# A change to a kernel

A Trainium2 kernel in Tile. Each change is traced through the code before it is run; then its result is given, and at the end why.

## The inputs

From the reference program:

~~~python
D_MODEL = 1024
BATCH = 1
SEQ = 256
DEPTH = 1
RET_HEADS = 4
RET_DK = 256
RET_DV = 512
RET_CHUNK = 128
RET_QK_W = RET_HEADS * RET_DK
RET_V_W = RET_HEADS * RET_DV
ATT_GROUPS = ((128, 1), (512, 4), (2048, 16))
N_ATT_GROUPS = len(ATT_GROUPS)
ATT_HEADS_PER_GROUP = 4
ATT_HEAD_DIM = 128
ATT_GROUP_W = ATT_HEADS_PER_GROUP * ATT_HEAD_DIM
N_ATT_HEADS = N_ATT_GROUPS * ATT_HEADS_PER_GROUP
REL_BUCKETS = 32
REL_MAX_DIST = 2048
D_FF = 4 * D_MODEL
N_BRANCHES = 2
RMS_EPS = 1e-6
GN_EPS = 1e-5
ROPE_BASE = 10000.0
IN_SIZES = ([RET_QK_W, RET_QK_W, RET_V_W, RET_V_W]
            + [ATT_GROUP_W] * (3 * N_ATT_GROUPS)
            + [D_MODEL] * N_BRANCHES)
IN_COLS = sum(IN_SIZES)
IN_OFFSETS = [sum(IN_SIZES[:i + 1]) for i in range(len(IN_SIZES) - 1)]
DEPTH_2 = 2
MLA_HEADS = 8
MLA_NOPE = 64
MLA_ROPE = 32
MLA_V = 64
MLA_Q_RANK = 256
MLA_KV_RANK = 128
Q_BLOCK = 128
POS_MAX_OFFSET = 4096
MLSTM_HEADS = 4
MLSTM_DH = 64
MLSTM_CHUNK = 64
M_INIT = -1e30
TOP_K = 2
def setup_inputs(seed=0):
    out = dict(first_inputs(seed))
    for name, value in second_inputs(seed + 1).items():
        if name != "x":
            out[name + "_2"] = value
    return out
def setup_inputs(seed=0):
    import zlib
    import numpy as np
    out = dict(_drawn_inputs(seed))
    spreads = {}
    factors = {'norm1_g': 3.435,
     'ret_gn_g': 5.767,
     'ret_gn_b': 5.675,
     'norm2_g': 2.747,
     'mla_q_norm_2': 8.0,
     'mla_kv_norm_2': 8.0,
     'mlstm_norm_2': 8.0,
     'ssd_conv_b_2': 8.0,
     'ssd_d_2': 8.0,
     'ssd_norm_2': 6.902,
     'router_group_b_2': 8.0,
     'router_expert_b_2': 7.161}
    for name, (base, spread) in spreads.items():
        noise = np.random.default_rng([zlib.crc32(name.encode()), seed]).standard_normal(out[name].shape)
        drawn = base * np.exp(spread * noise) if base else spread * noise
        out[name] = __import__('jax').numpy.asarray(drawn.astype(out[name].dtype))
    for name, factor in factors.items():
        out[name] = (out[name] * factor).astype(out[name].dtype)
    return out
~~~

## The kernel

This version passes the check below. Parts that the changes do not touch are left out, as marked.

~~~python
import itertools
import math
from contextlib import ExitStack, nullcontext
import numpy as np
import concourse.bass as bass
import concourse.tile as tile
from concourse import mybir
F32 = mybir.dt.float32
F32R = mybir.dt.float32r
I32 = mybir.dt.int32
AF = mybir.ActivationFunctionType
OP = mybir.AluOpType
AX = mybir.AxisListType
PSUM = bass.MemoryType.PSUM
DRAM = bass.MemoryType.DRAM
D = 1024
T = 256
KB = D // 128
# ... lines 19 to 61 left out
def backwards(ap):
    a = [list(e) for e in ap.ap]
# ... lines 64 to 66 left out
class Kern:
    BANKS = {"mm": "X", "acc": "X", "A": "A", "y": "A", "B": "B", "gu": "B"}
    def __init__(self, tc, ctx, I, out):
        self.tc, self.nc, self.I, self.out = tc, tc.nc, I, out
        self.ctx = ctx
        self.cp = ctx.enter_context(tc.tile_pool(name="cp", bufs=1))
        self.ring = ctx.enter_context(tc.tile_pool(name="ring", bufs=3))
        self.xp = ctx.enter_context(tc.tile_pool(name="xp", bufs=2))
        self.sm = ctx.enter_context(tc.tile_pool(name="sm", bufs=4))
# ... lines 76 to 79 left out
        self.gate = self.mark = None
    def psum(self, on=True):
# ... lines 82 to 88 left out
    def ps(self, *shape, tag="sm"):
        tag = next(self.turns) if tag == "sm" else self.BANKS[tag]
        return self.pp.tile(list(shape), F32, name=self.nm("ps"), tag=tag, bufs=4 if tag == "X" else 2)
# ... lines 92 to 94 left out
    def small(self, *shape, tag="s", bufs=None, dt=F32):
        bufs = bufs or (16 if tag in ("s1", "s2", "s4") else 8)
        return self.sm.tile(list(shape), dt, name=self.nm(tag), tag=tag, bufs=bufs)
    def wraw(self, parts, nkb, n, pool=None, tag="raw", bufs=None, tile=None):
# ... lines 99 to 106 left out
    def wsplit(self, raw, pool=None, wtag="w", bufs=None, later=False):
# ... lines 108 to 122 left out
    def wchunks(self, w, k0, k1, cols, free=None, **own):
        n = sum(c[1] for c in cols)
        step = CH // n
        for kb in range(k0, k1, step):
            m = min(step, k1 - kb)
            parts, o = [], 0
            for src, width in cols:
                parts.append((w[kb * 128 : (kb + m) * 128, src : src + width].rearrange("(k p) n -> p k n", p=128), o))
                o += width
            self.gate = self.mark if free is not None and (kb - k0) // step >= free else None
            hi, lo = self.early.pop(0) if self.early else self.wsplit(self.wraw(parts, m, n), **own)
            self.gate = None
            for j in range(m):
                yield kb + j, hi[:, j, :], lo[:, j, :]
# ... lines 137 to 141 left out
    def proj_nat(self, xT, w, cols, k0=0, k1=KB, tag="mm", apart=False, free=None):
# ... lines 143 to 148 left out
        if apart:
            chunks = list(chunks)
# ... lines 151 to 170 left out
    def proj_wide(self, xT, w, kbs, acc, xk0=0, first=True, last=True, hold=0, after=None, behind=False):
        held = []
# ... lines 173 to 175 left out
        for i, kb in enumerate(kbs):
            self.gate = self.mark if behind else None
            h, l = self.wsplit(self.wraw([(w[kb * 128 : kb * 128 + 128, 0:D].unsqueeze(1), 0)], 1, D))
# ... lines 179 to 185 left out
        for t in range(2 if held else 0):
# ... lines 187 to 189 left out
            if after:
                after(t)
    def held_wide(self, xT, w, kbs, acc, xk0=0):
        held = [self.wsplit(self.wraw([(w[kb * 128 : kb * 128 + 128, 0:D].unsqueeze(1), 0)], 1, D)) for kb in kbs]
        def run(t, c, some=range(len(kbs))):
# ... lines 195 to 199 left out
    def opening(self, l):
# ... lines 201 to 205 left out
        def load(i):
            p, k0, k1 = chunks[i]
            parts, o = [], 0
            for src, width in cols[p]:
                parts.append((w2[k0 * 128 : k1 * 128, src : src + width].rearrange("(k p) n -> p k n", p=128), o))
# ... lines 211 to 222 left out
    def rsqrt(self, dst, src, scale, eps):
        w = 1
        for d in src.shape[1:]:
            w *= d
        t = self.small(*src.shape, tag=f"rsq{w}", bufs=3)
        self.nc.gpsimd.tensor_scalar(t, src, scale, eps, op0=OP.mult, op1=OP.add)
        self.nc.gpsimd.tensor_tensor(dst, t, self.mhalf[:, :w] if len(src.shape) == 2 else
                                     self.mhalf[:, :w].rearrange("p (a b) -> p a b", a=src.shape[1]), op=OP.pow)
    def split_to(self, hi, lo, src):
        return self.nc.scalar.activation(hi, src, AF.Copy), self.nc.vector.tensor_sub(lo, src, hi)
    def transposed(self, x, t, xT, tag="sm"):
# ... lines 234 to 239 left out
        if t == 0:
            self.mark = i[1:]
    def new_T(self, name, dt=F32R):
        return [self.xp.tile([128, KB, 256], dt, name=self.nm(name), tag="xt", bufs=2) for _ in range(2)]
    def new_x(self, name):
        return self.xp.tile([128, 2, D], F32, name=self.nm(name), tag="xn", bufs=2)
    def row(self, pool, ap, n, tag, bufs=1, eng=None):
# ... lines 247 to 249 left out
    def setup(self):
        nc, I = self.nc, self.I
# ... lines 252 to 258 left out
        self.rank = self.cp.tile([128, 4], F32, name="rank")
# ... lines 260 to 266 left out
    def setup_rest(self):
# ... lines 268 to 271 left out
        for g in range(4):
            nc.gpsimd.memset(self.rank[:, g : g + 1], 4.0 - g)
            nc.gpsimd.memset(self.gbase[:, g : g + 1], 128.0 * g)
    def load_cols(self, dst, src, n, tag="sm"):
        nc = self.nc
        r = self.ring.tile([128, CH], F32, name=self.nm("raw"), tag="raw", bufs=RAW_BUFS)[:, :128]
        nc.sync.dma_start(r[:n], src)
# ... lines 279 to 281 left out
    def first(self, done, after):
        nc, I, tc = self.nc, self.I, self.tc
        V, S, G, PE, SY = nc.vector, nc.scalar, nc.gpsimd, nc.tensor, nc.sync
# ... lines 285 to 294 left out
        th = self.small(128, 8, tag="s8")
# ... lines 296 to 301 left out
        def ada_acc(cols, n, rows=8):
            wv = w_ada.rearrange("(p k) n -> p k n", k=8)
            acc = phase.tile([128, 512], F32, name=self.nm("ada"), tag="ada", bufs=2)[:, :n]
            step = CH // n
            raws = []
            for k0 in range(0, 8, step):
                parts, o = [], 0
                for src, width in cols:
                    parts.append((wv[:, k0 : k0 + step, src : src + width], o))
                    o += width
                raw = self.wraw(parts, step, n, pool=phase, tag="araw", bufs=ADA_BUFS if phase is pr else 2)
                raws += [raw[:, k] for k in range(step)]
            def sums():
                for k in range(rows):
# ... lines 316 to 319 left out
                    yield
            return acc, sums(), raws
        mod = self.cp.tile([128, 32], F32, name="mod")
        def ada_cols(which, kb, n, rows=8):
            base = which * 3 * D
            acc, sums, raws = ada_acc([(base + kb * 128, n * 128), (base + D + kb * 128, n * 128)], 2 * n * 128, rows)
            def rest():
# ... lines 327 to 337 left out
            return sums, rest
        gd = self.dp.tile([2, D], F32, name="gate_rows")
        def ada_row(which, j):
            base = (2 + 3 * which) * D + j * 512
            b = phase.tile([1, 512], F32, name=self.nm("arow"), tag="rt" if phase is pr else "arow", bufs=1)
            SY.dma_start(b, I["b_ada"][base : base + 512].unsqueeze(0))
# ... lines 344 to 350 left out
        def ada_block(kb):
            sums, rest = ada_cols(1, kb, 2)
            for _ in sums:
                pass
            rest()
# ... lines 356 to 362 left out
        ssq, rstd = self.small(128, 2, tag="s2"), self.small(128, 2, tag="s2")
# ... lines 364 to 373 left out
        def step(g, n=1):
            for _ in range(n):
                next(g, None)
        with tc.manual_schedule():
# ... lines 378 to 386 left out
            sums, rest = ada_cols(0, 0, len(START[0]), 8 - ADA_PE[0])
            step(sums, 8)
# ... lines 389 to 403 left out
            rest()
            def activations(kb, sums):
# ... lines 406 to 408 left out
                step(sums)
# ... lines 410 to 421 left out
            for i, g in enumerate(START):
                if i:
                    old, qk = qk, split_qk(g[0])
                    rest()
# ... lines 426 to 429 left out
                if i + 1 < len(START):
                    n = START[i + 1]
                    sums, rest = ada_cols(0, n[0], len(n), 8 - ADA_PE[i + 1])
# ... lines 433 to 436 left out
                if raws:
                    queries(g[0], *qk, (1,))
                    qk = self.wsplit(raws[0])
                    step(sums)
# ... lines 441 to 444 left out
                step(sums, 8)
# ... lines 446 to 476 left out
        rT, late = None, None
        for h in range(RET_H):
# ... lines 479 to 503 left out
            if late:
                ret_out(*late)
                late = None
# ... lines 507 to 513 left out
            rs = self.small(128, 2, tag="s2")
# ... lines 515 to 520 left out
            for t in range(2):
                V.tensor_scalar(y[:, t], o[t], mv[:, t, 0:1], rs[:, t : t + 1], op0=OP.subtract, op1=OP.mult)
# ... lines 523 to 535 left out
            if h % 2 == 1:
                late = (rT, (h - 1) * 4)
# ... lines 538 to 554 left out
        ret_out(*late)
        pr_.close()
        pt_ = ExitStack()
        pt = pt_.enter_context(tc.tile_pool(name="pt", bufs=2))
        phase = pt
        o_all, mx_all, den_all = [], [], []
        for g in range(ATT_G):
# ... lines 562 to 575 left out
            mx = pt.tile([128, 4, 2], F32, name=self.nm("mx"), tag="mx", bufs=3)
# ... lines 577 to 579 left out
            for h in range(4):
# ... lines 581 to 584 left out
                V.tensor_tensor_reduce(s[:, 0:256], p[:, 0:256], TB[:, h, :], 1.0, -1e30, OP.add, OP.max, mx[:, h, 1:2])
                V.tensor_tensor_reduce(s[:, 256:384], p[:, 256:384], TB[:, h, 128:256], 1.0, -1e30, OP.add, OP.max, mx[:, h, 0:1])
                V.tensor_scalar(nmx[:, h], mx[:, h], -1.0, None, op0=OP.mult)
# ... lines 588 to 601 left out
            mx_all.append(mx)
# ... lines 603 to 619 left out
        M = self.small(128, 4, 2, tag="s8")
        V.tensor_max(M, mx_all[0], mx_all[1])
        V.tensor_max(M, M, mx_all[2])
        W = [self.small(128, 4, 2, tag="s8") for _ in range(3)]
        tot = self.small(128, 4, 2, tag="s8")
        for g in range(3):
# ... lines 626 to 629 left out
            else:
                tt = self.small(128, 4, 2, tag="s8")
# ... lines 632 to 669 left out
        def residual(dst, src, acc, gate, t, c, ms):
# ... lines 671 to 673 left out
            V.tensor_add(dst[:, t, cs], src[:, t, cs], tmp)
# ... lines 675 to 678 left out
        def rms(rstd, ms):
            t = self.small(128, 1, tag="s1")
            G.tensor_scalar(t, ms[:, 0:1], ms[:, 1:2], 1e-6, op0=OP.add, op1=OP.add)
            G.tensor_tensor(rstd, t, self.mhalf[:, 0:1], op=OP.pow)
        def scaling(ms):
            rstd = self.small(128, 1, tag="s1")
# ... lines 685 to 693 left out
        def modulated(t, p):
# ... lines 695 to 700 left out
            for b in range(2):
                self.mark = self.split_to(h2T[0][:, 4 * b : 4 * b + 4, ts], h2T[1][:, 4 * b : 4 * b + 4, ts], tmp[b])
# ... lines 703 to 728 left out
        self.proj_wide(mT, I["w_o"], list(range(KB - hold)), acc, last=False)
        run = self.held_wide(mT, I["w_o"], list(range(KB - hold, KB)), acc)
        ms = [self.small(128, 2, tag="s2") for _ in range(2)]
# ... lines 732 to 775 left out
        def ff2(f, hh):
            self.proj_wide(hh, I["w_ff2"], list(range(f * 4, f * 4 + 4)), acc, xk0=f * 4, first=f == 0, last=False, behind=f == 0)
# ... lines 778 to 782 left out
        run = self.held_wide(prev, I["w_ff2"], list(range(nf * 4 - 4, nf * 4)), acc, nf * 4 - 4)
        ms = [self.small(128, 2, tag="s2") for _ in range(2)]
        rstd = [self.small(128, 1, tag="s1") for _ in range(2)]
# ... lines 786 to 789 left out
        for i in range(2):
            after("weights", i)()
        with tc.manual_schedule():
# ... lines 793 to 802 left out
            done(0, x2)
            run(1, 1, range(2, 4))
            square(x2, 1, 0, ms[1])
            hi = [after("weights", i) for i in (2, 3)]
# ... lines 807 to 810 left out
            for i in range(4):
                after("product", i)
            final(1, 0)
            final(1, 1)
            for i in range(4, 6):
                after("weights", i)()
            done(1, x2)
            for i in range(4, 6):
                after("product", i)
        pm_.close()
        return x2
    def second_setup(self):
        nc, I = self.nc, self.I
        V, S, G, SY = nc.vector, nc.scalar, nc.gpsimd, nc.sync
# ... lines 825 to 837 left out
        ang = self.small(128, 2, 16, tag="s32")
        kk = self.small(128, 2, 16, tag="s32")
# ... lines 840 to 843 left out
        V.tensor_scalar(kk, kk, big, None, op0=OP.subtract)
# ... lines 845 to 862 left out
        self.gs = pc.tile([128, 2, 40], F32, name="gs")
        for l in range(2):
            for i in range(2):
                c = l * 59 + 43 + 8 * i
                V.tensor_mul(self.gw[:, l, :, i * 20 : i * 20 + 20], self.wr[:, l], p2[:, c : c + 8].unsqueeze(2).to_broadcast([128, 8, 20]))
# ... lines 868 to 870 left out
            V.tensor_copy(self.gs[:, l], p)
            V.tensor_add(self.gs[:, l, 20:40], self.gs[:, l, 20:40], self.rows[:, l, 36:56])
# ... lines 873 to 875 left out
        V = self.nc.vector
# ... lines 877 to 883 left out
    def deviation(self, ssq):
        G = self.nc.gpsimd
        rs, u = self.small(128, 1, tag="s1"), self.small(128, 1, tag="s1")
# ... lines 887 to 889 left out
    def sums(self):
        return tuple(self.small(128, 2, tag="s2") for _ in range(3))
    def layer(self, l, x, xT, rounds, track, done, first=None, after=None):
        nc, I, tc = self.nc, self.I, self.tc
        V, S, G, PE, SY = nc.vector, nc.scalar, nc.gpsimd, nc.tensor, nc.sync
# ... lines 895 to 926 left out
        gt = self.small(128, 2, 16, tag="s32")
        v16 = self.small(128, 2, 16, tag="s32")
# ... lines 929 to 946 left out
        e = self.small(128, 2, 16, tag="s32")
        z = self.small(128, 2, 16, tag="s32")
        z2 = self.small(128, 2, 16, tag="s32")
        S.activation(e, v16, AF.Abs)
        S.activation(e, e, AF.Exp, scale=-1.0)
        V.tensor_scalar(z, e, 2.0, None, op0=OP.add)
# ... lines 953 to 958 left out
        V.scalar_tensor_tensor(e, e, 1.0, z, op0=OP.add, op1=OP.mult)
        V.tensor_scalar(e, e, 2.0, None, op0=OP.mult)
        sp = pa.tile([128, 2, 16], F32, name=self.nm("sp"), tag="sp", bufs=1)
        V.scalar_tensor_tensor(sp, v16, 0.0, e, op0=OP.max, op1=OP.add)
        spv = sp.rearrange("p t (d k h) -> p t d k h", d=2, k=2)
        R = self.small(128, 2, 16, tag="s32")
# ... lines 965 to 1022 left out
        wq = [self.wsplit(self.wraw([(I["mla_w_uq"][l][kb * 128 : kb * 128 + 128].unsqueeze(1), 0)], 1, 768)) for kb in range(2)]
        conv(0, a[0])
        conv(1, a[1])
        for t in range(2):
# ... lines 1027 to 1034 left out
            co = self.rope[:, 0, t].unsqueeze(1).to_broadcast([128, 9, 16])
            si = self.rope[:, 1, t].unsqueeze(1).to_broadcast([128, 9, 16])
# ... lines 1037 to 1043 left out
        uh, ul = self.wsplit(self.wraw([(I["mla_w_ukv"][l].unsqueeze(1), 0)], 1, 1024))
# ... lines 1045 to 1059 left out
        for hp in range(4):
# ... lines 1061 to 1066 left out
            V.tensor_copy(kT[64:96], kr[64:96].unsqueeze(1).to_broadcast([32, 2, 256]))
            kTs.append(kT)
        den = pa.tile([128, 2, 8], F32, name=self.nm("den"), tag="den", bufs=1)
        def attend(hp):
# ... lines 1071 to 1078 left out
            for j in range(2):
# ... lines 1080 to 1083 left out
                mx = self.small(128, 2, tag="s2")
                V.tensor_reduce(mx, p, axis=AX.X, op=OP.max)
                V.tensor_scalar(mx, mx, -(96.0 ** -0.5), None, op0=OP.mult)
                P = pa.tile([128, 2, 256], F32, name=self.nm("P"), tag="cv")
                for t in range(2):
                    S.activation(P[:, t], p[:, t], AF.Exp, bias=mx[:, t : t + 1], scale=96.0 ** -0.5, accum_out=den[:, t, h : h + 1])
# ... lines 1090 to 1105 left out
            V.tensor_mul(H[:, :, hp * 128 : hp * 128 + 128].rearrange("p t (h c) -> p t h c", c=64), p,
                         dr.unsqueeze(3).to_broadcast([128, 2, 2, 64]))
        def decay(d, kind, h):
            m = d * 8 + kind * 4 + h
            q = self.ps(128, 256, tag="B")
            PE.matmul(q, self.sel[:, m : m + 1].to_broadcast([48, 128]), us[:, 0 if kind else 1 + d], start=True, stop=True)
# ... lines 1112 to 1116 left out
            V.scalar_tensor_tensor(L[:, 0:256], q, UC[:, full, m : m + 1], mb, op0=OP.subtract, op1=OP.max)
            V.scalar_tensor_tensor(L[:, 256:384], q[:, hs], UC[:, half, m : m + 1], mh, op0=OP.subtract, op1=OP.max)
# ... lines 1119 to 1158 left out
        def space_end(g):
            gc = slice(g * 128, g * 128 + 128)
            ssq = self.small(128, 2, tag="s2")
            rst = self.small(128, 2, tag="s2")
# ... lines 1163 to 1176 left out
        def bulk(i):
            for _ in range(2):
                if i < 4:
                    kb, hw, lw = next(qk_)
# ... lines 1181 to 1184 left out
                else:
                    kb, hw, lw = next(vo_)
# ... lines 1187 to 1217 left out
        def heads_T(b):
# ... lines 1219 to 1221 left out
            if b < 4:
                self.split_to(hT[0][:, b], hT[1][:, b], p[:, 0])
            else:
                gain = p2[:, 35 + b : 36 + b]
                S.activation(hT[0][:, b], p[:, 0], AF.Copy, scale=gain)
                V.scalar_tensor_tensor(hT[1][:, b], p[:, 0], gain, hT[0][:, b], op0=OP.mult, op1=OP.subtract)
        def memory_end(hp):
            NDv = ND[:, :, :, 2 * hp : 2 * hp + 2]
            dd = self.small(128, 2, 2, 2, tag="s8")
            dn = self.small(128, 2, 2, 2, tag="s8")
            V.scalar_tensor_tensor(dd, NDv[:, :, :, :, 64], -1.0, NDv[:, :, :, :, 64], op0=OP.mult, op1=OP.max)
            V.tensor_max(dd, dd, EM[:, :, :, 2 * hp : 2 * hp + 2])
            V.reciprocal(dn, dd)
            hh = pa.tile([128, 2, 2, 2, 64], F32, name=self.nm("hh"), tag="th")
            for t in range(2):
                V.tensor_mul(hh[:, t], NDv[:, t, :, :, 0:64], dn[:, t].unsqueeze(3).to_broadcast([128, 2, 2, 64]))
            hs = pa.tile([128, 2, 2, 64], F32, name=self.nm("hsum"), tag="hs")
            V.tensor_add(hs, hh[:, :, 0], hh[:, :, 1])
            mu = self.small(128, 2, 2, tag="s4")
            va = self.small(128, 2, 2, tag="s4")
            rs = self.small(128, 2, 2, tag="s4")
            wide = lambda a: a.unsqueeze(3).to_broadcast([128, 2, 2, 64])
            V.tensor_reduce(mu, hs, axis=AX.X, op=OP.add)
            V.tensor_scalar(mu, mu, 1.0 / 64, None, op0=OP.mult)
            V.tensor_sub(hs, hs, wide(mu))
            S.activation(hh[:, :, 0], hs, AF.Square)
            V.tensor_reduce(va, hh[:, :, 0], axis=AX.X, op=OP.add)
            self.rsqrt(rs, va, 1.0 / 64, 1e-5)
            V.tensor_mul(hs, hs, wide(rs))
            hc = slice(hp * 128, hp * 128 + 128)
            V.scalar_tensor_tensor(H[:, :, 512 + hp * 128 : 640 + hp * 128], to[:, :, hc], 1.0, hs.rearrange("p t h c -> p t (h c)"),
                                   op0=OP.add, op1=OP.mult)
        w_out = I["w_out"][l]
        acc, wides = [], [int(u[1]) for u in ORDER if u[0] == "W"]
        def wide(b):
            if not acc:
                a = [self.ps(128, 512, tag="mm") for _ in range(4)]
                acc.extend([a[c], a[2 + c]] for c in range(2))
            self.proj_wide(hT, w_out, [b], acc, first=b == wides[0], last=False)
        units = {"A": attend, "B": bulk, "S": space, "M": memory, "E": memory_end, "F": space_end, "T": heads_T, "W": wide}
        for u in ORDER[:-1]:
            units[u[0]](int(u[1]))
        lg = self.small(128, 2, 20, tag="lg", bufs=1)
        xh = self.new_T("xh")
        xh = [a.rearrange("p a b -> p (a b)").rearrange("p (t d) -> p t d", t=2) for a in xh]
        og = self.small(128, 2, 4, tag="og", bufs=1)
        gm = self.small(128, 2, tag="gm", bufs=1)
        place = self.small(128, 2, 2, tag="pl", bufs=1)
        P = self.P = self.lp.tile([128, 2, 512], F32R, name=self.nm("P"), tag="P", bufs=1)
        half = [slice(c * 512, c * 512 + 512) for c in range(2)]
        nms, rs, rTs = [], [], []
        def rows(t, c):
            if c == 0:
                nms.append(self.sums())
                rTs.append(pa.tile([128, KB, 128], F32, name=self.nm("rT"), tag=("v", "ND")[t], bufs=1))
            self.residual2(r, t, c, x, acc[c][t], *nms[t])
            p = self.ps(128, 4, 128, tag="A")
            for j in range(4):
                PE.transpose(p[:, j], r[:, t, (4 * c + j) * 128 : (4 * c + j) * 128 + 128], self.ident)
            return lambda: S.activation(rTs[t][:, 4 * c : 4 * c + 4], p, AF.Copy)
        def logits(t):
            p = self.ps(128, 20, tag="B")
            for kb in range(KB):
                PE.matmul(p, rTs[t][:, kb], self.gw[:, l, kb, 0:20], start=kb == 0, stop=kb == KB - 1)
            return p
        def squares(t, c):
            self.squares(r, t, c, acc[c][t], *nms[t])
        def deviation(t):
            rs.append(self.deviation(nms[t][2]))
        def groups(t, p, out):
            V.scalar_tensor_tensor(lg[:, t], self.gs[:, l, 0:20], nms[t][1][:, 0:1], p, op0=OP.mult, op1=OP.add)
            V.scalar_tensor_tensor(lg[:, t], lg[:, t], rs[t], self.gs[:, l, 20:40], op0=OP.mult, op1=OP.add)
            yield from self.first_max(lg[:, t, 0:4], gm[:, t : t + 1], og[:, t])
            p = self.ps(128, 4, tag="B")
            PE.matmul(p, self.stri, og[:, t], start=True, stop=t == 0)
            if t:
                PE.matmul(p, self.ones, og[:, 0], start=False, stop=True)
            out.append(p)
            V.tensor_tensor_reduce(self.small(128, 4, tag="s8"), self.gbase, og[:, t], 1.0, 0.0, OP.mult, OP.add, place[:, t, 1:2])
        def slots(t, p):
# ... lines 1302 to 1339 stand in the diff
            V.scalar_tensor_tensor(x[:, t, half[c]], x[:, t, half[c]], rs[t], ln1[1][:, c], op0=OP.mult, op1=OP.add)
            S.activation(xh[0][:, t, half[c]], x[:, t, half[c]], AF.Copy)
        def low(t, c):
            V.tensor_sub(xh[1][:, t, half[c]], x[:, t, half[c]], xh[0][:, t, half[c]])
        def step(g, n=1):
            for _ in range(n):
                next(g, None)
        def mixed(a, b, n=1):
            for _ in a:
                step(b, n)
        comb = self.small(128, 2, 16, tag="comb", bufs=1)
        ln1 = [self.row(pa, I[n][l], D, tag, eng=SY).rearrange("p (c n) -> p c n", c=2) for n, tag in (("ln1_g", "qn"), ("ln1_b", "zc"))]
        run = self.held_wide(hT, w_out, LAST, acc)
        self.early = [self.wsplit(self.wraw(*self.gate_up_chunk(l, 0, 2 * j))) for j in range(min(EARLY, HI_BUFS - len(LAST)))]
        with tc.manual_schedule():
            end = [len(LAST) - 1]
            for t in range(1 + SPREAD):
                for c in range(2):
                    run(t, c, range(end[0]))
            units[ORDER[-1][0]](int(ORDER[-1][1]))
            run(0, 0, end)
            run(0, 1, end)
            rest = end if SPREAD else range(len(LAST))
            copy = rows(0, 0)
            run(1, 0, rest)
            copy()
            copy = rows(0, 1)
            run(1, 1, rest)
            copy()
            squares(0, 0)
            squares(0, 1)
            deviation(0)
            gained(0, 0)
            copy = rows(1, 0)
            gained(0, 1)
            p0 = logits(0)
            copy()
            copy = rows(1, 1)
            squares(1, 0)
            copy()
            p1 = logits(1)
# ... lines 1381 to 1387 stand in the diff
            gained(1, 0)
            normal(0, 0)
            for _ in groups(0, p0, at):
                pass
            normal(0, 1)
            s0 = slots(0, at[0])
            mixed(g1, s0)
            step(s0, 20)
            take(0, 0, 0)
# ... lines 1397 to 1403 stand in the diff
            normal(1, 1)
            low(1, 0)
            take(1, 0, 1)
# ... lines 1407 to 1415 stand in the diff
                                  start=t == 0 and kb % 2 == 0, stop=t == 1 and kb % 2 == 1)
    def gate_up_chunk(self, l, i, k0):
        ks = slice(k0 * 128, k0 * 128 + 256)
        return [(self.I[n][l, i, ks].rearrange("(k p) n -> p k n", p=128), o) for n, o in (("w_gate", 0), ("w_up", 256))], 2, 512
    def first_max(self, src, mx, oh, find=True):
        V = self.nc.vector
        r1 = self.small(128, 1, tag="s1")
        if find:
            V.tensor_reduce(mx, src, axis=AX.X, op=OP.max)
            yield
        V.scalar_tensor_tensor(oh, src, mx, self.rank, op0=OP.is_equal, op1=OP.mult)
        yield
        V.tensor_reduce(r1, oh, axis=AX.X, op=OP.max)
        yield
        V.tensor_scalar(oh, oh, r1, None, op0=OP.is_equal)
        yield
    def select(self, P, place, rd, t):
        V = self.nc.vector
        slot = self.small(128, 1, tag="s1")
        V.tensor_scalar(slot, place[:, t, 0:1], 127.5, 1024.0, op0=OP.is_lt if rd else OP.is_gt, op1=OP.mult)
        yield
        V.scalar_tensor_tensor(slot, slot, place[:, t, 1:2], place[:, t, 0:1], op0=OP.add, op1=OP.add)
        yield
        if rd:
            V.tensor_scalar(slot, slot, -128.0 * rd, None, op0=OP.add)
        V.tensor_scalar(P[:, t], self.iota, slot, None, op0=OP.is_equal)
        yield
    def moe(self, l, x, og, comb, place, xh, xp, late, rounds, track, done, after):
        nc, I, tc = self.nc, self.I, self.tc
        V, S, G, PE, SY = nc.vector, nc.scalar, nc.gpsimd, nc.tensor, nc.sync
        p2 = self.p2[:, l * 59 : l * 59 + 59]
        P = self.P
        st_ = ExitStack()
        pa = st_.enter_context(tc.tile_pool(name=f"moe{self.nm('')}", bufs=2))
        xg = [pa.tile([128, KB, 512], F32R, name=self.nm("xg"), tag=f"xg{i}", bufs=1) for i in range(2)]
        def gathered(p, hf, i, j):
            dst = xg[i][:, 2 * j : 2 * j + 2, hf * 256 : hf * 256 + 256]
            if i and j in LO_V:
                self.mark[1] = V.tensor_copy(dst, p)
            else:
                self.mark[0] = S.activation(dst, p, AF.Copy)
        def gather(hf):
            for i in range(2):
                p = [self.ps(128, 2, 256, tag="acc") for _ in range(4)]
                for t in range(2):
                    for c in range(2):
                        self.gather(p, xh, P, hf, t, c, i)
                for j in range(4):
# ... lines 1464 to 1483 stand in the diff
                    for _ in self.select(P, place, rd, t):
                        pass
                gather(0)
            Pf = P.bitcast(F32)
            cs_ = pa.tile([128, 4, 4], F32, name=self.nm("cslot"), tag="cslot", bufs=1)
            PT = pa.tile([128, 4, 256], F32R, name=self.nm("PT"), tag="PT", bufs=1)
            acc, ys = [], {}
            spare, late_ = self.new_x("far").rearrange("p a b -> p (a b)"), []
            count, spare_turn, late_turn = itertools.count(), itertools.cycle(range(2)), itertools.cycle(range(4))
            places = itertools.cycle(["spare"] * 2 + ["far"] * FAR_BUFS + ["late"] * (4 if rounds == 1 else 0) + ["ring"] * RAW_BUFS)
            def load(parts, nkb, n):
                i = next(count)
                if self.early:
                    return self.early.pop(0)
                own = {}
                if i >= FAR:
                    place = next(places)
                    if place == "far" and i >= FAR_LAST:
                        while place == "far":
                            place = next(places)
                    if place == "far":
                        own = dict(pool=pa, tag="far", bufs=FAR_BUFS)
                    elif place == "late":
                        if not late_:
                            late_.extend(a[:, 4 * c : 4 * c + 4].rearrange("p a b -> p (a b)") for a in self.new_T("far", F32) for c in range(2))
                        own = dict(tile=late_[next(late_turn)])
                    elif place == "spare":
                        far = next(spare_turn)
                        own = dict(tile=spare[:, far * CH : far * CH + CH])
                self.gate = ends if i < FREE else None
                w = self.wsplit(self.wraw(parts, nkb, n, **own))
                self.gate = None
                return w
            def shares():
                p = self.ps(128, 4, 4, tag="y")
                for g in range(4):
                    for t in range(2):
                        PE.matmul(p[:, g], Pf[:, t, g * 128 : g * 128 + 128], comb[:, t, g * 4 : g * 4 + 4],
                                  start=g == 0 and t == 0, stop=g == 3 and t == 1)
                V.tensor_copy(cs_, p[:, :, :])
            def gate_up(i, hh):
                hT = None
                g, e = divmod(i, 4)
                gs_ = slice(g * 128, g * 128 + 128)
                pg = self.ps(128, 512, tag="gu")
                for k0 in range(0, KB, 2):
                    hi, lo = load(*self.gate_up_chunk(l, i, k0))
                    for j in range(2):
                        kb = k0 + j
                        self.mm3(pg, (xg[0][:, kb, gs_], xg[1][:, kb, gs_]), (hi[:, j], lo[:, j]), kb == 0, kb == KB - 1)
                    if k0 == 0 and i == 1:
                        shares()
                    if k0 == (2 if i == 1 else 0) and i:
                        hT = turned(hh())
                def gated():
                    th = pa.tile([128, 256], F32, name=self.nm("th"), tag="th")
                    hh = pa.tile([128, 256], F32, name=self.nm("hh"), tag="hh")
                    S.activation(th, pg[:, 0:256], AF.Silu)
                    V.scalar_tensor_tensor(hh, pg[:, 256:512], cs_[:, g, e : e + 1], th, op0=OP.mult, op1=OP.mult)
                    return hh
                if i == 0:
                    return gated, None
                hh = gated()
                return lambda: hh, hT
            def turned(hh):
                p = self.ps(128, 2, 128, tag="gu")
                for j in range(2):
                    PE.transpose(p[:, j], hh[:, j * 128 : j * 128 + 128], self.ident)
                hT = [pa.tile([128, 2, 128], F32R, name=self.nm("ehT"), tag=f"ehT{i}") for i in range(2)]
                self.split_to(hT[0], hT[1], p)
                return hT
            def down_weights(i):
                return [load([(I["w_down"][l, i, j * 128 : j * 128 + 128].unsqueeze(1), 0)], 1, D) for j in range(2)]
            def down(i, hT, w):
                g, e = divmod(i, 4)
                if e == 0:
                    ys[g] = [self.ps(128, 512, tag="y") for _ in range(2)]
                for c in range(2):
                    cs = slice(c * 512, c * 512 + 512)
                    for j in range(2):
# ... lines 1564 to 1585 left out
            def top():
                cnt = self.small(128, 1, tag="s1")
                p = self.ps(128, 4, tag="acc")
                for t in range(2):
                    PE.matmul(p, self.ones, og[:, t], start=t == 0, stop=t == 1)
                V.tensor_reduce(cnt, p, axis=AX.X, op=OP.max)
                V.tensor_max(self.count, self.count, cnt)
            hh = None
            for i in range(16):
# ... lines 1595 to 1600 left out
                if i == SECOND:
                    gather(1)
                    turned_places()
                    if track:
# ... lines 1605 to 1609 left out
            last = rd == rounds - 1
            steps = after if last and after else lambda *_: lambda: None
            sums = [self.sums() for _ in range(2)]
            half = [slice(c * 512, c * 512 + 512) for c in range(2)]
            rs = {}
            def residual(t, c):
                self.residual2(x, t, c, x, acc[c][t], *sums[t])
            def squares(t):
                for c in range(2):
                    self.squares(x, t, c, acc[c][t], *sums[t])
                rs[t] = self.deviation(sums[t][2])
            def gained(t):
                for cs in half:
                    V.scalar_tensor_tensor(x[:, t, cs], x[:, t, cs], sums[t][1][:, 0:1], ln2[0][:, cs], op0=OP.add, op1=OP.mult)
            def normal(t, parts=half):
                for cs in parts:
                    V.scalar_tensor_tensor(x[:, t, cs], x[:, t, cs], rs[t], ln2[1][:, cs], op0=OP.mult, op1=OP.add)
            for i in range(2):
                steps("weights", i)()
            with tc.manual_schedule():
                hT = turned(hh())
                for g in (1, 2):
                    scatter(g, 0)
                down(15, hT, w)
                scatter(3, 0, [0])
                scatter(1, 1)
                scatter(3, 0, [1])
                scatter(2, 1)
                scatter(3, 1)
                if last and l == 1:
                    for c in range(2):
                        residual(0, c)
                    squares(0)
                    residual(1, 0)
                    gained(0)
                    residual(1, 1)
                    squares(1)
                    normal(0)
                    done(0, x)
                    gained(1)
                    for cs in half:
                        normal(1, [cs])
                        done(1, x, cs)
                elif last:
                    for c in range(2):
                        residual(0, c)
                    squares(0)
                    residual(1, 0)
                    gained(0)
                    lo = [steps("weights", i) for i in (2, 3)]
                    normal(0)
                    residual(1, 1)
                    done(0, x)
                    squares(1)
                    for f in lo:
                        f()
                    for i in range(4):
                        steps("product", i)
                    gained(1)
                    normal(1)
                    for i in range(4, 6):
                        steps("weights", i)()
                    done(1, x)
                    for i in range(4, 6):
                        steps("product", i)
            for t in range(0 if last else 2):
                for c in range(2):
                    V.scalar_tensor_tensor(x[:, t, half[c]], acc[c][t], 1.0 / ALPHA, x[:, t, half[c]], op0=OP.mult, op1=OP.add)
        st_.close()
        return x
ALPHA = 4 ** 0.25
CH = 1024
RAW_BUFS = 6
HI_BUFS = 6
ADA_BUFS = 4
ADA_PE = (1, 1, 1, 1, 0)
FAR_BUFS = 7
FAR = 8
FAR_LAST = 48
G1_FREE = 1
FREE = 8
REST = 3
SIDE = (0, 0, 0, 1, 1, 1, 1, 1, 1, 1, 1)
# ... lines 1693 to 1698 stand in the diff
LAST = [4, 5]
def layout(inp):
    a = {k: np.asarray(v) for k, v in inp.items()}
    A = np.ascontiguousarray
    blk = lambda v: v.reshape(-1, 128)
    r = {}
    r["x"] = A(a["x"][0])
    r["c"] = A(a["c"][0])
    for n in ("w_ada", "w_in", "w_ret_out", "w_att_out", "w_o", "w_ff1", "w_ff2", "b_ada"):
        r[n] = A(a[n][0])
    r["rel_bias"] = A(a["rel_bias"])
    r["norm_f_g"] = A(a["norm_f_g"])
    b = a["b_ada"][0].reshape(6, 8, 128)
    r["p1"] = A(np.concatenate([b[0], b[1], b[3], b[4], blk(a["norm1_g"][0]), blk(a["norm2_g"][0]),
                                blk(a["ret_gn_g"][0]), blk(a["ret_gn_b"][0])]))
    rows = []
    for l in range(2):
        rows += [blk(a["mla_q_norm_2"][l]), blk(a["mla_kv_norm_2"][l]), blk(a["ssd_conv_w_2"][l]),
                 blk(a["ssd_conv_b_2"][l]), blk(a["mlstm_norm_2"][l]), blk(a["ssd_norm_2"][l]),
                 blk(a["ln1_g_2"][l]), blk(a["ln1_b_2"][l])]
    r["p2"] = A(np.concatenate(rows))
    r["positions"] = A(a["positions_2"][0])
    for n in ("w_in", "mla_w_uq", "mla_w_ukv", "w_out", "ln1_g", "ln1_b", "ln2_g", "ln2_b"):
        r[n if n in ("mla_w_uq", "mla_w_ukv", "w_out") or n[:2] == "ln" else n + "_2"] = A(a[n + "_2"])
    for n in ("w_gate", "w_up", "w_down"):
        r[n] = A(a[f"expert_{n}_2"])
    r["rows"] = A(np.concatenate([a["mlstm_gate_bias_2"].reshape(2, 16), a["ssd_dt_bias_2"].reshape(2, 8), a["ssd_a_log_2"].reshape(2, 8),
                                  a["ssd_d_2"], a["router_group_b_2"], a["router_expert_b_2"].reshape(2, 16)], 1))
    r["w_router"] = A(np.concatenate([a["router_group_w_2"], a["router_expert_w_2"].transpose(0, 2, 1, 3).reshape(2, D, 16)], 2))
    r.update(host_constants())
    return r
def build(tc, I, out, part=0):
    nc = tc.nc
    with ExitStack() as ctx:
        k = Kern(tc, ctx, I, out)
        tile_ = lambda ap, t: ap[t * 128 : t * 128 + 128]
        put = lambda dst: lambda t, x, cs=slice(0, D): nc.sync.dma_start(tile_(dst, t)[:, cs], x[:, t, cs])
        if part == 1:
            k.first(put(out), lambda *_: lambda: None)
            k.psum(False)
            return
        keep = k.dp.tile([T, D], F32, name="keep")
        nxt = {}
        def turn(tag):
            def f(t, x):
                if t == 0:
                    nxt["xT"] = k.new_T("xT")
                k.transposed(x, t, nxt["xT"], tag=tag)
            return f
        def start(t, x):
            nc.gpsimd.dma_start(tile_(keep, t), x[:, t])
            turn("sm" if t else "mm")(t, x)
        def after(l):
            def f(what, i):
                if ("first", l) not in nxt:
                    nxt["first", l] = k.opening(l)
                    for j in range(3):
                        nxt["first", l][0](j)
                load, split, run, _ = nxt["first", l]
                if what == "product":
                    return run(i, 0, nxt["xT"])
                if i + 3 < 7:
                    load(i + 3)
                return split(i)
            return f
        def again(src):
            x = k.new_x("xin")
            for t in range(2):
                nc.sync.dma_start(x[:, t], tile_(src, t))
            return x
        if part == 2:
            k.psum()
            k.setup()
            k.setup_rest()
            k.load_cols(k.p2, I["p2"], 118)
            k.second_setup()
            x = again(I["x"])
            for t in range(2):
                start(t, x)
        else:
            x = k.first(start, after(0))
# ... lines 1780 to 1782 left out
        def layers(x, rounds, track):
            x = k.layer(0, x, nxt["xT"], rounds, track, turn("y"), nxt.pop(("first", 0), None), after(1) if rounds == 1 else None)
            k.layer(1, x, nxt["xT"], rounds, track, put(out), nxt.pop(("first", 1), None))
# ... lines 1786 to 1797 left out
def kernel(**inputs):
    import concourse.bacc as bacc
    from concourse.bass_utils import run_bass_kernel_spmd
# ... lines 1801 to 1810 left out
~~~

## The check

Each version is built for the chip and then run in the instruction-level simulator with its race detector on. The run must end, and the outputs must be finite and agree with the reference within bounds. A version can fail by a data race, a semaphore race, a deadlock, NaN or inf, wrong values, a read of memory that it has not written, or a refusal by the build. The simulator fills memory that was never written with NaN and refuses most reads of bytes that still belong to an earlier tile. Tile gives a tile its slot at its first write; tiles of one tag take their slots in the order in which the code first writes them, while other ready work may be reordered; a deadlock over slots is found when the kernel is built. The race detector takes semaphore waits and drains, with what follows from them, as order. Queue order serves between TensorE's matmuls and transposes, except in the row-tile case below; on another engine it does not order a compute instruction's write after an earlier compute instruction's read, whatever the distance. It also counts as data races, when nothing orders them, two engines on one PSUM bank and 32-partition quadrant, reads included; two matmuls from different row tiles of one tiling mode into one bank and quadrant; and two Pool instructions in which different Q7 cores both read or both write the same 16 partitions, the cores being counted from each operand's start partition. A wait on an engine's compute instruction covers its earlier compute instructions. Most reads of SBUF or PSUM bytes last written under another tensor's name are refused, padding included.

## Change 1, to the kernel above

~~~diff
--- before.py
+++ after.py
@@ -1302,38 +1302,58 @@
             V.tensor_tensor_reduce(self.small(128, 4, tag="s8"), p, og[:, t], 1.0, 0.0, OP.mult, OP.add, place[:, t, 0:1])
             yield
             yield from self.select(P, place, 0, t)
-        def shares(t):
-            one, four = lambda: self.small(128, 1, tag="s1"), lambda: self.small(128, 4, tag="s8")
-            d, e = (self.small(128, 8, tag="s8") for _ in range(2))
-            el4, el, rest, ce, o1, o2 = self.small(128, 4, 4, tag="s32"), four(), four(), four(), four(), four()
-            m1, m2, gs, q = one(), one(), one(), one()
-            V.tensor_mul(el4, lg[:, t, 4:20].rearrange("p (g e) -> p g e", g=4), og[:, t].unsqueeze(2).to_broadcast([128, 4, 4]))
+        def shares():
+            two, four = lambda: self.small(128, 2, tag="s2"), lambda: self.small(128, 2, 4, tag="s8")
+            over = lambda a: a.unsqueeze(2).to_broadcast([128, 2, 4])
+            rank = self.rank.unsqueeze(1).to_broadcast([128, 2, 4])
+            d, e = (self.small(128, 2, 8, tag="s16", bufs=1) for _ in range(2))
+            el4, el, rest, ce, o1, o2 = self.small(128, 2, 4, 4, tag="s32"), four(), four(), four(), four(), four()
+            m1, m2, gs, q = two(), two(), two(), two()
+            def first_max(src, mx, oh):
+                r = two()
+                V.tensor_tensor(oh, src, over(mx), op=OP.is_equal)
+                yield
+                V.tensor_tensor(oh, oh, rank, op=OP.mult)
+                yield
+                V.tensor_reduce(r, oh, axis=AX.X, op=OP.max)
+                yield
+                V.tensor_tensor(oh, oh, over(r), op=OP.is_equal)
+                yield
+            V.tensor_mul(el4, lg[:, :, 4:20].rearrange("p t (g e) -> p t g e", g=4), og.unsqueeze(3).to_broadcast([128, 2, 4, 4]))
             yield
-            V.tensor_scalar(d[:, 0:4], lg[:, t, 0:4], gm[:, t : t + 1], None, op0=OP.subtract)
+            V.tensor_sub(d[:, :, 0:4], lg[:, :, 0:4], over(gm))
             yield
-            V.tensor_reduce(el, el4.rearrange("p g e -> p e g"), axis=AX.X, op=OP.add)
+            V.tensor_reduce(el, el4.rearrange("p t g e -> p t e g"), axis=AX.X, op=OP.add)
             yield
             V.tensor_reduce(m1, el, axis=AX.X, op=OP.max)
             yield
-            V.tensor_scalar(d[:, 4:8], el, m1, None, op0=OP.subtract)
+            V.tensor_sub(d[:, :, 4:8], el, over(m1))
             yield
             S.activation(e, d, AF.Exp)
-            yield from self.first_max(el, m1, o1, False)
+            yield from first_max(el, m1, o1)
             V.scalar_tensor_tensor(rest, o1, -1e30, el, op0=OP.mult, op1=OP.add)
             yield
-            V.tensor_reduce(gs, e[:, 0:4], axis=AX.X, op=OP.add)
+            V.tensor_reduce(gs, e[:, :, 0:4], axis=AX.X, op=OP.add)
             yield
-            yield from self.first_max(rest, m2, o2)
-            V.tensor_tensor_reduce(four(), o2, e[:, 4:8], 1.0, 0.0, OP.mult, OP.add, m2)
+            V.tensor_reduce(m2, rest, axis=AX.X, op=OP.max)
+            yield
+            yield from first_max(rest, m2, o2)
+            V.tensor_mul(rest, o2, e[:, :, 4:8])
+            yield
+            V.tensor_reduce(m2, rest, axis=AX.X, op=OP.add)
             yield
             V.scalar_tensor_tensor(q, m2, 1.0, gs, op0=OP.add, op1=OP.mult)
             yield
-            V.scalar_tensor_tensor(ce, o2, m2, o1, op0=OP.mult, op1=OP.add)
+            V.tensor_mul(ce, o2, over(m2))
             yield
             V.reciprocal(q, q)
             yield
-            V.scalar_tensor_tensor(comb[:, t].rearrange("p (g e) -> p g e", g=4), og[:, t].unsqueeze(2).to_broadcast([128, 4, 4]), q,
-                                   ce.unsqueeze(1).to_broadcast([128, 4, 4]), op0=OP.mult, op1=OP.mult)
+            V.tensor_add(ce, ce, o1)
+            yield
+            V.tensor_mul(rest, og, over(q))
+            yield
+            V.tensor_mul(comb.rearrange("p t (g e) -> p t g e", g=4), rest.unsqueeze(3).to_broadcast([128, 2, 4, 4]),
+                         ce.unsqueeze(2).to_broadcast([128, 2, 4, 4]))
         def gained(t, c):
             V.scalar_tensor_tensor(x[:, t, half[c]], r[:, t, half[c]], nms[t][1][:, 0:1], ln1[0][:, c], op0=OP.add, op1=OP.mult)
         def normal(t, c):
@@ -1381,7 +1401,7 @@
             squares(1, 1)
             deviation(1)
             at = []
-            sh = [shares(0), shares(1)]
+            sh = shares()
             g1 = groups(1, p1, at)
             xp = [[self.ps(128, 2, 256, tag="acc") for _ in range(4)], [self.ps(128, 2, 256, tag="A") for _ in range(2)]]
             take = lambda t, c, i: self.gather(xp[i], xh, P, 0, t, c, i)
@@ -1397,7 +1417,7 @@
             take(0, 1, 0)
             gained(1, 1)
             normal(1, 0)
-            mixed(slots(1, at[1]), sh[0])
+            mixed(slots(1, at[1]), sh)
             take(1, 0, 0)
             low(0, 0)
             take(0, 0, 1)
@@ -1407,9 +1427,9 @@
             take(1, 1, 0)
             low(0, 1)
             low(1, 1)
-            mixed(sh[0], sh[1])
+            step(sh, HEAD)
         st_.close()
-        return self.moe(l, x, og, comb, place, xh, xp, sh[1], rounds, track, done, after)
+        return self.moe(l, x, og, comb, place, xh, xp, sh, rounds, track, done, after)
     def gather(self, p, xh, P, hf, t, c, i):
         for kb in range(4 * c, 4 * c + 4):
             self.nc.tensor.matmul(p[kb // 2][:, kb % 2], xh[i][:, t, kb * 128 : kb * 128 + 128], P[:, t, hf * 256 : hf * 256 + 256],
@@ -1464,20 +1484,23 @@
                     gathered(p[j], hf, i, j)
         self.mark = [None, None]
         with tc.manual_schedule():
+            def step():
+                for _ in range(LATE):
+                    next(late, None)
             for i in range(2):
                 for j in range(2):
                     gathered(xp[i][j], 0, i, j)
-                    next(late, None)
+                    step()
             xp[1] += [self.ps(128, 2, 256, tag="acc") for _ in range(2)]
             for t in range(2):
                 self.gather(xp[1], xh, P, 0, t, 1, 1)
             for i in range(2):
                 for j in range(2, 4):
                     gathered(xp[i][j], 0, i, j)
-                    next(late, None)
+                    step()
             for _ in late:
                 pass
-        ends = list(self.mark)
+        ends = [m for m in self.mark if m]
         for rd in range(rounds):
             if rd:
                 for t in range(2):
@@ -1693,6 +1716,8 @@
 START = ((0,), (1,), (2, 3), (4, 5), (6, 7))
 EARLY = 1
 SPREAD = 1
+HEAD = 0
+LATE = 1
 SECOND = 0
 LO_V = (0, 2)
 ORDER = "A0 B0 S0 B1 A1 B2 S1 B3 A2 B4 S2 B5 A3 B6 S3 F0 B7 T0 F1 M0 M1 W0 T1 T2 M2 T3 E0 M3 W1 T6 T4 E1 T7 W2 W3 W6 W7 T5".split()
~~~

### Trace

1. The diff, hunk by hunk.
 - `shares(t)` becomes `shares()`, working on both row tiles at once. New shapes: `[128,2]` under tag `s2`, `[128,2,4]` under `s8`, `[128,2,4,4]` under `s32`, and `d, e` `[128,2,8]` under a new tag `s16` with `bufs=1`. A local `first_max` replaces the method. `comb` is written by one `tensor_mul`.
 - `sh` becomes one generator, and `mixed(slots(1, at[1]), sh)` drives it.
 - The layer's tail becomes `step(sh, HEAD)`, and `sh` goes to `moe` as `late`.
 - In `moe`, a local `step()` advances `late` by `LATE`. `ends` drops empty marks.
 - Constants: `HEAD = 0`, `LATE = 1`.

2. Inputs of `shares()`. Who writes `lg[:, 1]`, `og[:, 1]` and `gm[:, 1]` before the first read? The generator body runs first inside `mixed(slots(1, at[1]), sh)`. Before that, `for _ in groups(0, p0, at)` ends, and `mixed(g1, s0)` iterates `g1` to its end. `groups` writes `lg[:, t]` twice, and `first_max` fills `gm[:, t : t + 1]` and `og[:, t]`. Both halves are therefore traced before the first `V.tensor_mul(el4, ...)`, on the same engine, and Tile tracks the read-after-write. `at[1]` exists as well, from `out.append(p)`.

3. Shapes.
 - `el4` is `[128,2,4,4]`; `lg[:, :, 4:20]` rearranges to (t, g, e), and `og.unsqueeze(3)` broadcasts over e. Three free dimensions.
 - `el4.rearrange("p t g e -> p t e g")` with `axis=AX.X` sums over g and leaves (t, e), which is `el`'s shape `[128,2,4]`.
 - `over(gm)`, `over(m1)` and `over(q)` are `[128,2,1]` broadcast to 4.
 - `self.rank` is `[128,4]`, so `unsqueeze(1)` broadcasts over t.
 - `comb` views as (t, g, e), with `rest` spread over e and `ce` over g.
 All operands are SBUF fp32 starting at partition 0, on VectorE and ScalarE. These shapes agree.

4. Values. The old method took `(src == mx) * rank`, its maximum, then equality; the local one does the same in four instructions. `rest = o1 * -1e30 + el` is kept. `m2` first holds the second maximum; `first_max(rest, m2, o2)` reads it, and afterwards `V.tensor_mul(rest, o2, e[:, :, 4:8])` and a sum put the weight in `m2`. `rest` is overwritten only after `first_max` has used it. Then `q = 1/((m2+1)*gs)`, `ce = o2*m2 + o1`, `rest = og*q`, `comb = rest*ce`. This equals the old product, up to the order of multiplication.

5. Slots of the shared tags. `small` gives `s2` 16 slots and `s8` and `s32` 8 each.
 - `s8`: `el, rest, ce, o1, o2` are five tiles; the discarded outputs of `groups` and `slots` die at their single write. That leaves room within 8.
 - `s2`: `m1, m2, gs, q` and two `r` make six, beside six from the two `sums()` calls; 12 of 16.
 - `s32`: one `el4`.
 Nothing here needs a slot whose holder depends on a later instruction.

6. Slots of `s16`. The line is `d, e = (self.small(128, 2, 8, tag="s16", bufs=1) for _ in range(2))`. Does `small` still hand out 8 slots? It computes `bufs = bufs or (16 if ... else 8)`; 1 is truthy, so 1 is kept and reaches `self.sm.tile(..., tag=tag, bufs=bufs)`. Tiles of one tag share `bufs` slots. So `d` and `e` are two tiles over one slot.

 The first writes, by hand:
 - `V.tensor_sub(d[:, :, 0:4], lg[:, :, 0:4], over(gm))` is `d`'s first write, and `d` takes slot 0.
 - `V.tensor_sub(d[:, :, 4:8], el, over(m1))` fills the rest of `d`.
 - `S.activation(e, d, AF.Exp)` is `e`'s first write, so `e` needs a slot here. Slot 0 is the only one and belongs to `d`.

 When is `d` released? Its release depends on all of its accessors, and the last one is this same activation, which reads `d`. The activation needs a slot that comes free only after the activation. Could reordering help? No order gives `e` a slot before the instruction that reads `d`. Could `e` be written first elsewhere? Its other uses, `e[:, :, 0:4]` and `e[:, :, 4:8]`, are reads. This is a closed wait of one instruction on itself.

7. Could the old code have met the same thing? It used `self.small(128, 8, tag="s8")` twice, with 8 slots, so `d` and `e` sat in different ones. The single-buffer tags `lg`, `og`, `gm`, `pl` and `comb` each have one tile per layer in the printed lines, and none is the source of its successor's first write. No printed line uses `s16` elsewhere; left-out lines could, but this call still asks for one buffer.

8. Does the schedule matter? Where is the activation reached? It is the instruction after the fifth `yield` from the tensor operations (`el4`, `d` low, `el`, `m1`, `d` high). `mixed` gives one step per trip of `slots(1)`, and `HEAD = 0` adds none. The remainder goes to `moe`, in eight calls of `step()`, then `for _ in late: pass`. Wherever the activation lands, it is traced and has the same need.

9. The remaining places. In `moe`, `late` outlives `st_.close()`, but its tiles come from `self.sm`, which is entered on `ctx`, so they survive. The local `step` takes no argument and is called without one. `self.mark` gets `mark[0]` from ScalarE copies, and `mark[1]` from `i == 1` with j 0 and 2, so both are set and the filter drops neither. `comb` is complete before `shares()` in `gate_up`, because `late` is drained first. These hold.

10. Weighing. The arithmetic, inputs and operands hold up, as do the other tags. One fault is found and it is certain on every schedule: `e` cannot obtain the only `s16` slot while `d` is live, and the instruction creating `e` is `d`'s last reader. A slot deadlock is found at build, before any value or race. The forecast is a deadlock at `S.activation(e, d, AF.Exp)`, in layer 0's router.

Verdict before the run: it deadlocks (chance of passing: 4 in 100).

### Result

The version deadlocked.

~~~text
DeadlockException: Deadlock detected!
Tile raw_1495_8563 (needed by I-8564, InstDMACopy from kernel.py::105) is waiting for a slot of tag 'raw' of pool 'ring' (bufs=6); all of that tag's slots are held by raw_1454_8393, raw_1457_8406, raw_1460_8419, raw_1480_8503, raw_1484_8526, raw_1492_8550.
Tile s16_1431_8291 (needed by I-8344, InstActivation from kernel.py::1332) is waiting for a slot of tag 's16' of pool 'sm' (bufs=1); all of that tag's slots are held by s16_1430_8290.
Tile far_1585_8893 (needed by I-8894, InstDMACopy from kernel.py::105) is waiting for a slot of tag 'far' of pool 'moe_1443' (bufs=7); all of that tag's slots are held by far_1507_8605, far_1513_8625, far_1516_8638, far_1519_8651, far_1524_8668, far_1527_8674, far_1531_8693.
If the tiles on a line above must be live at the same time, raise bufs= for their tag or give some of them another tag.
  line 1832, in kernel: with tile.TileContext(nc) as tc:
~~~

## Trying a fix

Step 6 found it. In the message, `s16_1431_8291` is `e`, wanted by I-8344, the `AF.Exp` activation, while `s16_1430_8290` is `d`, holding the one buffer. The `raw` and `far` lines are likely queues behind that stall. Since `d` has no later reader, exponentiating in place suffices.

~~~diff
--- before.py
+++ after.py
@@ -1307,5 +1307,5 @@
             over = lambda a: a.unsqueeze(2).to_broadcast([128, 2, 4])
             rank = self.rank.unsqueeze(1).to_broadcast([128, 2, 4])
-            d, e = (self.small(128, 2, 8, tag="s16", bufs=1) for _ in range(2))
+            d = e = self.small(128, 2, 8, tag="s16", bufs=1)
             el4, el, rest, ce, o1, o2 = self.small(128, 2, 4, 4, tag="s32"), four(), four(), four(), four(), four()
             m1, m2, gs, q = two(), two(), two(), two()
~~~

One tile now fills the single `s16` buffer, so the activation needs no second slot; layer 1 takes it after layer 0's last read. Both differences are written before the exponential and only exponentials are read after it. `S.activation(e, e, AF.Exp, scale=-1.0)` already works in place. No space is added. The remaining risk is a second fault behind the `raw` or `far` waits, which are expected to clear once `late` can finish. Chance of passing: 90 in 100.

The patched version passed the check.

The pass bears out the forecast: with one tile exponentiated in place, the router's work finishes, and the waits on `raw` and `far`, which the try called likely queues behind the stall, are gone too. The patch cures the fault and adds no buffer. It gives up only the unexponentiated differences, which no line reads afterwards. The patched version was not run on a chip.

## Why change 1 failed

Tile gives a tile its slot at its first write and frees it after its last accessor. An instruction that reads one tile for the last time and writes another of the same tag for the first time therefore needs two slots, whatever the order. That rule is Tile's behaviour, and the build enforces it. Before the change, tag `s8` with its 8 slots gave `d` and `e` one each.

On a chip. The build stops while the instructions are being ordered, so no program exists and nothing reaches a chip.

The trace in hindsight. The forecast was right, and step 6 decided it. Recounted, `slots` yields four times and `HEAD` adds nothing, so the activation, which follows the fifth yield of `shares`, runs in the second `step()` of `moe`; that agrees with step 8. The message lists neither `s2` nor `s8`, in keeping with step 5. Step 10's layer 0 is not named by the message. The patched version's pass bears out the shapes in step 3 and the values in step 4: its outputs agree with the reference within the bounds.

To carry over. Under any tag, count the tiles that must be live at once: if the first write of one tile must come before the last use of another, or is made by an instruction that reads that other tile, the tag needs a slot for each, unless the two can be one tile worked in place.
